# A change to a kernel

A Trainium2 kernel in raw Bass. Each change is traced through the code before it is run; then its result is given, and at the end why.

## The inputs

From the reference program:

~~~python
D_MODEL = 1024
BATCH = 1
SEQ = 256
DEPTH = 2
D_SSM = D_MODEL // 2
SSM_GROUP = 16
SSM_GROUPS = D_SSM // SSM_GROUP
SSM_STATE = 64
DT_MIN = 1e-3
DT_MAX = 1e-1
D_ATTN = D_MODEL - D_SSM
HEAD_DIM = 64
N_HEADS = D_ATTN // HEAD_DIM
MOBA_BLOCK = 256
MOBA_TOPK = 3
Q_CHUNK = 32
REL_BUCKETS = 32
REL_MAX_DIST = 128
CONV_WIDTH = 31
D_CONV = D_MODEL
FFN_HIDDEN = 2816
FFN_CONV_WIDTH = 3
N_EVEN = (DEPTH + 1) // 2
N_ODD = DEPTH // 2
EPS = 1e-6
_first_inputs = first_inputs
_narrow_inputs = first_inputs
GRID_W = 64
CTX_LEN = 256
N_MIXERS = 2
N_MLA = (DEPTH + 1) // 2
N_HYENA = DEPTH // 2
MLA_HEADS = 16
QK_NOPE = 64
QK_ROPE = 32
QK_DIM = QK_NOPE + QK_ROPE
V_HEAD = 64
Q_LORA = 512
KV_LORA = 256
ROPE_THETA = 10000.0
Q_BLOCK = 128
HY_BANDS = 16
HY_POS_DIM = 1 + 2 * HY_BANDS
HY_FILTER_HIDDEN = 64
HY_DECAY_SLOW = math.log(100.0) / 1.5
HY_DECAY_FAST = math.log(100.0) / 0.3
HY_FILTER_INIT = 0.02
D_FF = 2816
F32 = jnp.float32
_drawn_inputs = setup_inputs
def setup_inputs(seed=0):
    out = dict(first_inputs(seed))
    for name, value in second_inputs(seed + 1).items():
        if name != "x":
            out[name + "_2"] = value
    return out
def setup_inputs(seed=0):
    import zlib
    import numpy as np
    out = dict(_drawn_inputs(seed))
    spreads = {}
    factors = {'ctx_2': 8.0,
     'c_ctx_2': 8.0,
     'mod_b_2': 8.0,
     'norm_mix_g_2': 8.0,
     'norm_ffn_g_2': 22.964,
     'mla_w_dq_2': 8.0,
     'mla_g_q_2': 8.0,
     'mla_w_uq_2': 8.0,
     'mla_w_dkv_2': 6.514,
     'mla_g_kv_2': 8.0,
     'mla_w_uk_2': 8.0,
     'mla_w_uv_2': 6.418,
     'mla_w_o_2': 6.906,
     'hy_b_in_2': 8.0,
     'hy_conv_b_2': 8.0,
     'hy_f_b1_2': 4.041,
     'hy_f_freq1_2': 8.0,
     'hy_f_b2_2': 3.249,
     'hy_f_freq2_2': 8.0,
     'hy_decay_2': 4.539,
     'hy_b_out_2': 64.0,
     'ffn_conv_b_2': 61.019}
    for name, (base, spread) in spreads.items():
        noise = np.random.default_rng([zlib.crc32(name.encode()), seed]).standard_normal(out[name].shape)
        drawn = base * np.exp(spread * noise) if base else spread * noise
        out[name] = jnp.asarray(drawn.astype(out[name].dtype))
    for name, factor in factors.items():
        out[name] = (out[name] * factor).astype(out[name].dtype)
    return out
~~~

## The kernel

This version passes the check below. Parts that the changes do not touch are left out, as marked.

~~~python
from contextlib import ExitStack
import numpy as np
import concourse.bass as bass
from concourse import mybir
F32 = mybir.dt.float32
F32R = mybir.dt.float32r
BF16 = mybir.dt.bfloat16
ALU = mybir.AluOpType
ACT = mybir.ActivationFunctionType
AX_X = mybir.AxisListType.X
STOP = 99
P = 128
T = 256
D = 1024
DT = D // P
# ... lines 16 to 20 left out
SSM_G, SSM_H, SSM_P = 32, 16, 64
ST = SSM_G * SSM_P // P
UT = SSM_G * SSM_H // P
# ... lines 24 to 33 left out
PAR = [("norm_g", 32), ("mod_b", 96), ("ssm_a_re", 16), ("ssm_a_im", 16),
# ... lines 35 to 39 left out
COL, _n = {}, 0
for _name, _rows in PAR:
    COL[_name] = _n
    _n += _rows
PAR_ROWS = _n
PAR_T = -(-PAR_ROWS // P)
MOD_COLS = 384
# ... lines 47 to 52 stand in the diff
    t = np.arange(T)
    ident = np.eye(P, dtype=np.float32)
    import math
    onehot = np.zeros((33, 2 * T), np.float32)
# ... lines 57 to 67 left out
    g = (np.arange(P) // SSM_H) % 2
# ... lines 69 to 71 left out
    row, col = np.repeat(np.arange(T // 64, dtype=np.float32), 64), np.tile(np.arange(64, dtype=np.float32), T // 64)
    ar, ac = row[:, None] * inv, col[:, None] * inv
# ... lines 74 to 98 left out
        self.sem, self.n = sem, 0
# ... lines 100 to 103 left out
def build(nc, A, out):
    with ExitStack() as ctx:
# ... lines 106 to 108 left out
        def sem(name):
            if name not in names:
                names[name] = ctx.enter_context(nc.semaphore(name))
            return names[name]
# ... lines 113 to 118 left out
        hf = sb("hf", [P, DT, T])
        sq = sb("sq", [P, DT, T])
        par = sb("par", [P, PAR_T * P])
        mod = sb("mod", [P, 5, 48])
# ... lines 123 to 131 left out
        def at(off, *shape):
            n = int(np.prod(shape))
            assert off + n <= ARENA, (off, shape)
            v = arena[:, off:off + n]
            if len(shape) == 2:
                v = v.rearrange("p (a b) -> p a b", a=shape[0])
            if len(shape) == 3:
                v = v.rearrange("p (a b c) -> p a b c", a=shape[0], b=shape[1])
            return v
        HALF = DT // 2 * MOD_COLS
        START_SLOTS = 3
        mod_acc = [at(START_SLOTS * HALF + i * 2 * MOD_COLS, 2, MOD_COLS) for i in range(3)]
        ffn0 = START_SLOTS * HALF + 3 * 2 * MOD_COLS
        gate_c, up_c, gate_s, act_f = (at(ffn0 + 512 * i, 2, T) for i in range(4))
        FREE = ffn0 + 4 * 512
        mod_w = [at((0 if i < START_SLOTS else FREE - START_SLOTS * HALF) + i * HALF, DT // 2, MOD_COLS) for i in range(MOD_SLOTS)]
        xtok = at(ffn0, 2, D)
        out_tok = at(0, 2, D)
        e_re, e_im = at(FREE, ST, T), at(FREE + ST * T, ST, T)
        TAIL = FREE + 2 * ST * T
        par_raw = at(TAIL, PAR_T, P)
        c_rows = at(TAIL + PAR_T * P, P)[0:24, :]
# ... lines 154 to 164 stand in the diff
        back_a, back_b = (at(PREP + 3584 + 512 * i, 2, T) for i in range(2))
# ... lines 166 to 171 stand in the diff
        sig = at(FREE + DT * (T + TAPS - 1), 2, T)
        mean = at(FREE + DT * (T + TAPS - 1) + 512, T)
        diag = [at(ffn0 + i * P, P) for i in range(2 * PE_TAPS)]
        ctx_w = [at(i * DT * CTX_COLS, DT, CTX_COLS) for i in range(3)]
        v_mla = at(0, 2 * KEYS // T, D)
# ... lines 177 to 180 left out
        ctx_tok, w_pe_pad = at(FREE, 2, D), None
# ... lines 182 to 184 left out
        mla_mod_w = [at(FREE + i * HALF, DT // 2, MOD_COLS) for i in range(MLA_MOD_SLOTS)]
        mla_mod_acc = [at(FREE + MLA_MOD_SLOTS * HALF + i * 2 * MOD_COLS, 2, MOD_COLS) for i in range(2)]
# ... lines 187 to 189 left out
        hy_v = at(7168, 2, D)
        hy_s, hy_d = at(9216, 2, D), at(11264, 2, D)
        y_re, y_im = hy_s, hy_d
        f_re, f_im = at(13312, 2, D), at(15360, 2, D)
        decay = at(13312, D)
# ... lines 195 to 206 left out
        hy_window = hf[:].rearrange("p (a b) c -> p a (b c)", a=2)
        hy_fwd, hy_bwd = at(15360, D), at(16384, D)
        hy_tmp = at(11264 + 2 * T, T)[0:HY_HID, :]
        def mla_s(h, t):
            return hf[:].rearrange("p (a t b) c -> p a t (b c)", a=2, t=2)[:, h % 2, t, :]
# ... lines 212 to 215 left out
        bank = [ctx.enter_context(nc.psum_tensor(f"bank{i}", [P, 512], F32)) for i in range(8)]
# ... lines 217 to 224 left out
        Q = {}
# ... lines 226 to 244 left out
        LAST_FFN = 3
        MB = {0: 0, 1: MOD_BLOCKS, 3: 2 * MOD_BLOCKS, 4: 3 * MOD_BLOCKS}
# ... lines 247 to 249 left out
        def source(name, c):
            if name == "ab_in":
                return cols(A["ab_w_in"][0], c, 256)
            if name == "glu":
                return cols(A["ssm_glu_w"][0], 0, 512)
            if name == "ab_out":
                return cols(A["ab_w_out"][0], c, 256)
            if name == "cm_in":
                return cols(A["cm_w_in"][0], (c % 2) * 4 + c // 2, 256)
            if name == "cm_out":
                return cols(A["cm_w_out"][0], c, 256)
            if name == "dq":
                return cols(A["mla_w_dq_2"][0], c, 256)
            if name == "dkv" and c == 0:
                return cols(A["mla_w_dkv_2"][0], 0, 256)
            if name == "dkv":
                w = A["mla_w_dkv_2"][0].rearrange("(k p) n -> p k n", p=P)
                return [(slice(None), slice(ROPE * i, ROPE * i + ROPE), w[:, :, KVL:KVL + ROPE]) for i in range(4)] \
                    + [(slice(None), slice(P, 2 * P), w[:, :, 0:P])]
            if name == "uq":
                w = A["mla_w_uq_2"][0].rearrange("(k p) (h c) -> p k h c", p=P, h=MH)
                w = w[:, :, 8 * c:8 * c + 8, 0:NOPE] if c < 2 else w[:, :, :, NOPE:]
                return [(slice(k, k + 1), slice(None), w[:, k]) for k in range(QL // P)]
            if name == "ukv":
                return cols(A[("mla_w_uk_2", "mla_w_uv_2")[c]][0], 0, D)
            if name == "mla_out":
                return cols(A["mla_w_o_2"][0], c, 256)
            if name == "hy_in":
                return cols(A["hy_w_in_2"][0], HY[c], 256)
            if name == "hy_out":
                return cols(A["hy_w_out_2"][0], c, 256)
            raise KeyError(name)
        raw_landed = [sem(f"raw_landed{i}") for i in range(SLOTS)]
        hi_done, lo_done, chunk_done = sem("hi_done"), sem("lo_done"), sem("chunk_done")
        bank_free = sem("bank_free")
        mod_landed = [sem(f"mod_landed{i}") for i in range(MOD_SLOTS)]
        mla_mod_landed = [sem(f"mla_mod_landed{i}") for i in range(MLA_MOD_SLOTS)]
# ... lines 287 to 295 stand in the diff
        for name, n in (("ab_in", 8), ("glu", 2), ("ab_out", 4), ("ffn0", 0), ("cm_in", 8), ("cm_out", 4), ("ffn1", 0),
                        ("dq", 2), ("dkv", 3), ("uq", 6), ("ukv", 16), ("mla_out", 4), ("ffn2", 0), ("hy_in", 12), ("hy_y", 4),
                        ("hy_out", 4)):
            FILL[name] = _f
            _f += n
        def ffn_columns(f):
            if f < 2:
                return Q[f"ffn{f}"], [COL["ffn_dw_w"] + (3 * f + t) * FT for t in range(3)], None, COL["ffn_dw_b"] + f * FT, None
            w, b = COL["ffn_conv_w_2"] + (f - 2) * 6 * FT, COL["ffn_conv_b_2"] + (f - 2) * 2 * FT
# ... lines 305 to 308 left out
        def column(name, k=0):
            return lambda t, n=1: par[:, COL[name] + 8 * k + t:COL[name] + 8 * k + t + n]
        def norm_of(src, g, l=None, sh=0, kt=DT, width=D, parts=(h_hi, h_lo)):
            return dict(src=src, kt=kt, width=width, g=g, l=l, sh=sh, parts=parts)
        q_parts = (h_hi[:, 0:QL // P, :], h_lo[:, 0:QL // P, :])
        NORMS = [norm_of(x, column("norm_g", 0), 0, 0), norm_of(x, column("norm_g", 1), 0, 24),
                 norm_of(x, column("norm_g", 2), 1, 0), norm_of(hf, None), norm_of(x, column("norm_g", 3), 1, 24),
                 norm_of(x, column("final_g"), parts=None),
                 norm_of(x, column("norm_mix_g_2"), 3, 0), norm_of(ctx_t, column("norm_mix_g_2"), 2, 0, parts=(a_hi, a_lo)),
                 norm_of(c_q, column("mla_g_q_2"), kt=QL // P, width=QL, parts=q_parts)]
        for e in range(2):
            NORMS.append(norm_of(c_kv[:, :, e, :], column("mla_g_kv_2"), kt=KVL // P, width=KVL,
                                 parts=tuple(kv_part(v)[:, :, e, :] for v in (a_hi, a_lo))))
        NORMS += [norm_of(x, column("norm_ffn_g_2", 0), 3, 24), norm_of(x, column("norm_mix_g_2", 1), 4, 0),
                  norm_of(x, column("norm_ffn_g_2", 1), 4, 24), norm_of(x, column("final_g_2"), parts=None)]
        LAYER_NORM, FINAL, FINAL_2 = 3, 5, 14
        FFN_NORM = {0: 1, 1: 4, 2: 11, 3: 13}
        SQ, SCALED, H = [0], [0], [0]
        for n, v in enumerate(NORMS):
# ... lines 328 to 330 left out
            H.append(H[-1] + (pairs if n not in (FINAL, FINAL_2) else 0))
        PART = {"attention": [1, 2], "glu": [3, 4], "ssm": [5, 6], "mla_out": [7, 8, 9, 10], "hy_out": [11, 12, 13, 14]}
# ... lines 333 to 335 left out
            return v[:, 2 * p:2 * p + 2, :]
        LANDED, _seen = [], [0] * SLOTS
        for name, n in stream:
            for c in range(n):
# ... lines 340 to 345 stand in the diff
            src = src.rearrange(f"{dims} -> ({dims})") if len(src.shape) > 1 else src
            src = src.rearrange("(r k) -> r k", k=P)
            r = 0
            while r < n:
                row = COL[name] + r
                k = min(n - r, P - row % P)
                par_pieces.append((src[r:r + k, :], par_raw[row % P:row % P + k, row // P, :]))
                r += k
        @block.sync
        def _(sp):
            sp.dma_start(ident[:], A["ident"]).then_inc(sem("ident_landed"), 16)
            for i, name in enumerate(("c", "c_2", "c_ctx_2")):
                src = A[name] if len(A[name].shape) == 1 else A[name].rearrange("a b -> (a b)")
                sp.dma_start(c_rows[8 * i:8 * i + 8, :], src.rearrange("(r k) -> r k", k=P)).then_inc(sem("c_landed"), 16)
            def load(q, src, i=None):
                s = q % SLOTS
                more = 0 if i is None else 6 * i
                if q >= SLOTS:
                    sp.wait_ge(hi_done, q - SLOTS + 1 + more)
                    sp.wait_ge(lo_done, q - SLOTS + 1 + more)
                if not isinstance(src, list):
                    sp.dma_start(raw[s][:].rearrange("p (k n) -> p k n", k=src.shape[1]), src).then_inc(raw_landed[s], 16)
                    return
                kt = D // P if len(src) == 5 else QL // P
                dst = raw[s][:].rearrange("p (k n) -> p k n", k=kt)
                for ks, ns, piece in src:
                    d = dst[:, ks, ns]
                    if len(src) == 4:
                        d = d.rearrange("p o (h c) -> p (o h) c", c=piece.shape[2])
                    sp.dma_start(d, piece).then_inc(raw_landed[s], 16)
            def load_mod(m, w, block_at, kh, i=None):
                more = 0 if i is None else 6 * i
                buf, landed, _, n = MOD_HALF[m]
                if m >= n:
                    sp.wait_ge(sem("mod_used"), m - n + 1 + more)
                src = w.rearrange("(k p) n -> p k n", p=P)[:, kh * 4:(kh + 1) * 4, bass.ds(block_at * MOD_COLS, MOD_COLS)]
                sp.dma_start(buf, src).then_inc(landed, 16)
            def load_ctx_mod(b):
                if b >= 3:
                    sp.wait_ge(sem("ctx_mod_done"), b - 2)
                sp.dma_start(ctx_w[b % 3], cols(A["mod_w_2"][0], b, CTX_COLS)).then_inc(sem(f"ctx_mod_landed{b % 3}"), 16)
            def load_plain(name, c0=0, c1=None):
                for c in range(c0, dict(stream)[name] if c1 is None else c1):
                    load(Q[name] + c, source(name, c))
            def load_ffn(f, mw, b0):
                w, q = FFN[f], Q[f"ffn{f}"]
                load(q, cols(w["gate"], 0, 256))
                load(q + 1, cols(w["up"], 0, 256))
                with sp.Fori(0, 5) as i:
                    for e in range(2):
                        s = 2 * i + 1 + e
                        for j, src in enumerate((w["gate"].rearrange("(k p) n -> p k n", p=P)[:, :, bass.ds(s * 256, 256)],
                                                 w["up"].rearrange("(k p) n -> p k n", p=P)[:, :, bass.ds(s * 256, 256)],
                                                 w["down"].rearrange("(k p) n -> p k n", p=P)[:, bass.ds((s - 1) * 2, 2), :])):
                            load(q + 2 + 3 * e + j, src, i)
                            if mw is not None:
                                if e == j == 0:
                                    sp.wait_ge(sem("h_ready"), H[FFN_NORM[f] + 1])
                                m = 3 * e + j
                                load_mod(2 * b0 + m, mw, 3 * i + m // 2, m % 2, i)
                load(q + 32, rows(w["down"], FT // 2 - 1, 256))
# ... lines 407 to 421 stand in the diff
                        sp.dma_start(c_nat[:, e], A[n][0].rearrange("(t g) h p -> (g h) t p", t=UT)).then_inc(sem("bc_landed"), 16)
            sp.wait_ge(sem("bias_copied"), 16)
            sp.wait_ge(sem("h_ready"), H[1])
            for h in range(HEADS):
                if h == 4:
                    load_plain("glu")
                    for c in range(2):
                        load(Q["ab_out"] + c, source("ab_out", c))
                if h >= 4:
                    sp.wait_ge(sem("scores_used"), h - 3)
                for qt in range(2):
                    row = A["bias_copies"][h, 0:1, :]
                    skew = bass.AP(row.tensor, row.offset + T - 1 - qt * P, [[2 * T - 1, P], [1, T]])
                    sp.dma_start(sq[:, 2 * (h % 4) + qt, :], skew).then_inc(sem(f"bias_back{h // 4}"), 16)
            for c in range(2, 4):
                load(Q["ab_out"] + c, source("ab_out", c))
            load_ffn(0, A["mod_w"][1], MB[1])
            load_plain("cm_in", 0, 5)
            sp.wait_ge(sem("mod_turned"), MB[1] + MOD_BLOCKS)
            for b in range(3):
                load_ctx_mod(b)
            load_plain("cm_in", 5)
            load_plain("cm_out", 0, 2)
            load_ctx_mod(3)
            load_plain("cm_out", 2, 3)
            for b in range(4, CTX_BLOCKS):
                load_ctx_mod(b)
            load_plain("cm_out", 3)
            load_ffn(1, A["mod_w_2"][0], MB[3])
            for name in ("dq", "dkv"):
                load_plain(name)
                if name == "dq":
                    sp.wait_ge(sem("mod_used"), 2 * MB[4])
                    sp.dma_start(ctx_tok, A["ctx_2"][0].rearrange("(t p) d -> p t d", p=P)).then_inc(sem("ctx_landed"), 16)
                    for n, dst in (("rope_cos", rope_cos), ("rope_sin", rope_sin), ("turn", turn_w)):
                        sp.dma_start(dst, A[n]).then_inc(sem("rope_landed"), 16)
            for name in ("uq", "ukv", "mla_out"):
                load_plain(name)
            sp.wait_ge(sem("q_pe_ready"), 1)
            for b in range(MOD_BLOCKS):
                for kh in range(2):
                    load_mod(2 * (MB[4] + b) + kh, A["mod_w_2"][1], b, kh)
            load_ffn(2, None, None)
            load_plain("hy_in", 0, 3)
            for n, dst in (("dft", dft), ("idft", idft)):
                sp.dma_start(dst, A[n].rearrange("p (a b t) -> p a b t", a=2, b=2)).then_inc(sem("hy_landed"), 16)
            sp.dma_start(pos, A["hy_z"]).then_inc(sem("hy_landed"), 16)
            sp.dma_start(hy_w[0], A["hy_f_w1_2"][0]).then_inc(sem("hy_landed"), 16)
            sp.dma_start(hy_w[1], A["hy_f_w2_2"][0]).then_inc(sem("hy_landed"), 16)
            for i, n in enumerate(("hy_f_b1_2", "hy_f_freq1_2", "hy_f_b2_2", "hy_f_freq2_2")):
                sp.dma_start(hy_cols[0:HY_HID, i:i + 1], A[n].rearrange("a k -> k a")).then_inc(sem("hy_landed"), 16)
            sp.dma_start(hy_cols[:, 4:6], A["hy_negt"]).then_inc(sem("hy_landed"), 16)
            sp.dma_start(decay, A["hy_decay_2"][0].partition_broadcast(P)).then_inc(sem("hy_landed"), 16)
            sp.wait_ge(sem("h_ready"), H[13])
            sp.dma_start(sq[0:HY_HID].rearrange("p a b -> p (a b)"), A["hy_f_w3_2"][0]).then_inc(sem("hy_w3_landed"), 16)
            load_plain("hy_in", 3, 12)
            load_plain("hy_out")
            load_ffn(3, None, None)
            for b in range(2):
                for t in range(2):
                    sp.wait_ge(sem("out_turned"), 2 * b + t + 1)
                    sp.dma_start(out[t * P:(t + 1) * P, 512 * b:512 * b + 512], out_tok[:, t, 512 * b:512 * b + 512]).then_inc(sem("stored"), 16)
            sp.wait_ge(sem("stored"), 64)
        @block.gpsimd
        def _(pool):
            done = Count(sem("pool_chain"))
            def link(ins):
                pool.wait_ge(done.sem, done.on(ins))
# ... lines 490 to 510 left out
            for j in range(ST):
# ... lines 512 to 520 left out
                nc.gpsimd.tensor_tensor(s_[:, 1, :], back_a[:, 1, :], back_b[:, 0, :], ALU.add).then_inc(sem("state_ready"), 1)
        @block.scalar
        def _(act):
# ... lines 524 to 542 left out
            def norm_upper(n):
                v = NORMS[n]
                for p in range(v["kt"] // 2):
                    act.wait_ge(sem("scaled"), SCALED[n] + p + 1)
                    for k in range(2 * p, 2 * p + 2):
                        if v["l"] is None:
                            ins = nc.scalar.activation(v["parts"][0][:, k, :], hf[:, k, :], ACT.Copy)
                        else:
                            ins = nc.scalar.activation(v["parts"][0][:, k, :], hf[:, k, :], ACT.Identity,
                                                       bias=mod[:, v["l"], v["sh"] + k:v["sh"] + k + 1])
                    ins.then_inc(sem("upper_ready"), 1)
            def norm_x(n, ready=None):
                for p in range(DT // 2):
                    if ready is not None:
                        act.wait_ge(sem("x_ready"), ready + p + 1)
# ... lines 558 to 589 left out
            act.dma_start(A["bias_row"], bias_row).then_inc(sem("bias_out"), 16)
            hi_upto(2)
            act.wait_ge(sem("bias_out"), 16)
# ... lines 593 to 595 left out
            for c in range(8):
                q = Q["ab_in"] + c
                act.wait_ge(chunk_done, q + 1)
                src = bank[4 + (FILL["ab_in"] + c) % 2][:].rearrange("p (a b) -> p a b", a=2)
                if c < 6:
                    dst = (u_t, q_t, k_t)[c // 2][:, (c % 2) * 2:(c % 2) * 2 + 2, :]
# ... lines 602 to 609 stand in the diff
            pT = [hf[:, 4 + 2 * i:6 + 2 * i, :] for i in range(2)]
            for h in range(HEADS):
                act.wait_ge(sem("peak_ready"), h + 1)
                for qt in range(2):
                    s = hf[:, 2 * (h % 2) + qt, :]
                    k = 4 * (h % 2) + qt
                    ins = nc.scalar.activation(s, s, ACT.Exp, bias=small[:, k:k + 1], accum_out=small[:, k + 2:k + 3])
# ... lines 617 to 625 left out
            for n in range(UT):
# ... lines 627 to 631 left out
            q = Q["glu"]
            act.wait_ge(chunk_done, q + 1)
            for n in range(UT):
                c0 = COL["ssm_glu_b"] + n
                ins = nc.scalar.activation(u_t[:, n, :], half(4 + n // 2, n % 2), ACT.Sigmoid, bias=par[:, c0:c0 + 1])
# ... lines 637 to 642 left out
            projection_norm("ab_out", 1)
            def ffn(f):
                last, two = f == LAST_FFN, f >= 2
                q0, wb, wu, bb, bu_ = ffn_columns(f)
                center = 1 if two else 2
                done = f * (FT // 2)
                def step(s, q, i=None):
# ... lines 650 to 652 left out
                    for e in range(2):
                        ins = nc.scalar.activation(gate_c[:, e, :], half(4, e), ACT.Identity,
                                                   scale=par[:, bass.ds(wb[center] + 2 * s + e, 1)],
                                                   bias=par[:, bass.ds(bb + 2 * s + e, 1)])
                    ins.then_inc(sem("tap_ready"), 1)
                    yield
                    if two:
# ... lines 660 to 662 left out
                        for e in range(2):
                            ins = nc.scalar.activation(up_c[:, e, :], half(5, e), ACT.Identity,
                                                       scale=par[:, bass.ds(wu[center] + 2 * s + e, 1)],
                                                       bias=par[:, bass.ds(bu_ + 2 * s + e, 1)])
# ... lines 667 to 702 left out
            for p in range(4):
# ... lines 704 to 713 left out
                for e in range(2):
                    for t in range(PE_TAPS):
# ... lines 716 to 718 left out
                        nc.scalar.activation(diag[n], ident[:], ACT.Copy, scale=par[:, c0:c0 + 1]).then_inc(sem("diag_ready"), 1)
# ... lines 720 to 806 left out
            for j, c in enumerate(HY):
# ... lines 808 to 811 left out
                for e in range(2):
                    c0 = COL["hy_b_in_2"] + 2 * c + e
                    ins = nc.scalar.activation(z_b[j % 2][:, e, :], half(4 + fill % 2, e), ACT.Identity, bias=par[:, c0:c0 + 1])
# ... lines 815 to 845 left out
        def _(dve):
            chain = Count(sem("dve_chain"))
            def link(ins):
                dve.wait_ge(chain.sem, chain.on(ins))
# ... lines 850 to 856 left out
                    lo(nxt[0])
                    nxt[0] += 1
            nc.vector.memset(ones[:], 1.0)
            nc.vector.memset(eps[:], EPS)
# ... lines 861 to 867 stand in the diff
                last = [None, None]
                for kt in range(DT):
                    kh, e = kt // 4, kt % 2
                    buf, landed, n, _ = MOD_HALF[2 * b + kh]
                    w = buf[:, kt % 4, :]
                    c = silu_c[:, c0 + kt:c0 + kt + 1]
                    if kt % 4 == 0:
                        dve.wait_ge(landed, n + 16 * per)
                    if kt < 2:
                        ins = nc.vector.tensor_scalar(acc[:, e, :], w, c, None, ALU.mult)
                    else:
                        if last[e] is None:
                            dve.wait_ge(sem("mod_used"), 2 * b + 1 + 6 * per)
                        else:
                            chain_wait(last[e])
                        ins = nc.vector.scalar_tensor_tensor(acc[:, e, :], w, c, acc[:, e, :], ALU.mult, ALU.add)
                    if kt == DT // 2 - 1 or kt == DT - 1 and not merge:
                        ins.then_inc(sem("mod_used"), 1)
                        last[e] = None
                    else:
                        last[e] = chain.on(ins)
                if merge:
                    chain_wait(last[1])
                    nc.vector.tensor_tensor(acc[:, 0, :], acc[:, 0, :], acc[:, 1, :], ALU.add).then_inc(sem("mod_used"), 1)
# ... lines 892 to 895 left out
            for b in range(4):
                mod_block(b, 0)
            for t in range(3):
                n = min(512, PAR_ROWS - 512 * t)
                dve.wait_ge(sem("par_turned"), t + 1)
                nc.vector.tensor_copy(par[:, 512 * t:512 * t + n], bank[t][:, 0:n]).then_inc(sem("par_ready"), 1)
# ... lines 902 to 905 left out
            lr, li = (par[:, COL[n]:COL[n] + ST] for n in ("ssm_a_re", "ssm_a_im"))
# ... lines 907 to 909 left out
            def reduce_angle(dst, src, tmp):
# ... lines 911 to 915 left out
                link(nc.vector.tensor_scalar(tmp, src, float(1 / two_pi), magic, ALU.mult, ALU.add))
                link(nc.vector.tensor_scalar(tmp, tmp, magic, None, ALU.subtract))
                link(nc.vector.scalar_tensor_tensor(dst, tmp, -hi_, src, ALU.mult, ALU.add))
                link(nc.vector.scalar_tensor_tensor(dst, tmp, -mid, dst, ALU.mult, ALU.add))
                link(nc.vector.scalar_tensor_tensor(dst, tmp, -low, dst, ALU.mult, ALU.add))
# ... lines 921 to 923 left out
            link(nc.vector.tensor_scalar(r_, cols_[:, 6, :], float(np.pi / 2), None, ALU.add))
# ... lines 925 to 935 left out
            link(nc.vector.tensor_tensor(den, n0, n1, ALU.add))
            link(nc.vector.reciprocal(den, den))
            link(nc.vector.tensor_scalar(abr, abr, -1.0, None, ALU.add))
            nc.vector.tensor_tensor(n0, abr, lr, ALU.mult)
            link(nc.vector.tensor_tensor(n1, abi, li, ALU.mult))
            link(nc.vector.tensor_tensor(cr, n0, n1, ALU.add))
# ... lines 942 to 945 left out
            link(nc.vector.tensor_tensor(ci, ci, den, ALU.mult))
            dve.wait_ge(sem("bias_row_done"), 1)
            nc.vector.tensor_copy(bias_row, bank[7][0:HEADS, :]).then_inc(sem("bias_row_ready"), 1)
# ... lines 949 to 960 stand in the diff
                dve.wait_ge(sem("rstd_ready"), n + 1)
            def norm(n):
                v = NORMS[n]
                if n:
                    dve.wait_ge(sem("h_ready"), H[n])
                gain = v["g"]
                if v["l"] is not None:
                    sc = v["sh"] + 8
                    link(nc.vector.scalar_tensor_tensor(gains[:, n % 2, :], mod[:, v["l"], sc:sc + 8], 1.0, v["g"](0, DT), ALU.add, ALU.mult))
# ... lines 970 to 972 left out
                def scaled(p):
                    for k in range(2 * p, 2 * p + 2):
                        ins = nc.vector.scalar_tensor_tensor(hf[:, k, :], v["src"][:, k, :], gain(k), rstd[:], ALU.mult, ALU.mult)
                    ins.then_inc(sem("scaled"), 1)
                def lower(p):
                    dve.wait_ge(sem("upper_ready"), SCALED[n] + p + 1)
                    for k in range(2 * p, 2 * p + 2):
                        up, low = v["parts"][0][:, k, :].bitcast(F32), v["parts"][1][:, k, :]
                        if v["l"] is None:
                            ins = nc.vector.tensor_tensor(low, hf[:, k, :], up, ALU.subtract)
                        else:
                            ins = nc.vector.scalar_tensor_tensor(low, hf[:, k, :], mod[:, v["l"], v["sh"] + k:v["sh"] + k + 1], up,
                                                                 ALU.add, ALU.subtract)
                    ins.then_inc(sem("h_ready"), 1)
# ... lines 987 to 989 left out
                        scaled(p + 1)
                    lower(p)
            lo_upto(2)
# ... lines 993 to 1001 stand in the diff
                    for e, (p0, p1, op) in enumerate(((br, bi, ALU.subtract), (bi, br, ALU.add))):
                        nc.vector.tensor_tensor(b_tmp[:, 0], p0, crb, ALU.mult)
                        link(nc.vector.tensor_tensor(b_tmp[:, 1], p1, cib, ALU.mult))
                        for a in range(2):
                            r = slice(64 * a, 64 * a + 64)
                            ins = nc.vector.tensor_tensor(b_wide[r, e, :, SSM_H * a:SSM_H * a + SSM_H], b_tmp[r, 0], b_tmp[r, 1], op)
                        link(ins)
                    for e, sign in ((0, 1.0), (1, -1.0)):
                        for a in range(2):
                            ins = nc.vector.tensor_scalar(c_wide[:, e, :, SSM_P * a:SSM_P * a + SSM_P], c_nat[:, e], parity[:, a:a + 1],
                                                          sign, ALU.mult, ALU.mult)
                    ins.then_inc(sem("bc_wide"), 1)
                if c == 6:
                    for b, dst in enumerate((b_turned, c_turned)):
                        for e in range(2):
                            dve.wait_ge(sem("bc_turned"), 2 * b + e + 1)
# ... lines 1018 to 1023 stand in the diff
                nc.vector.tensor_tensor(rot_a, bu, e_re[:, j, :].unsqueeze(1).broadcast_to([P, 2, T]), ALU.mult)
                nc.vector.tensor_tensor(rot_b, bu, e_im[:, j, :].unsqueeze(1).broadcast_to([P, 2, T]), ALU.mult).then_inc(sem("bu_used"), 1)
                dve.wait_ge(sem("bu_used"), j + 1)
                n0_ = chain.on(nc.vector.tensor_tensor(rot_w[:, 0, :], rot_a[:, 0, :], rot_b[:, 1, :], ALU.add))
# ... lines 1028 to 1030 left out
                for e, n in enumerate((n0_, n1_)):
                    chain_wait(n)
                    ins = nc.vector.tensor_tensor_scan(z_buf[j % 2][:, e, :], mag[:, j:j + 1].broadcast_to([P, T]), rot_w[:, e, :],
                                                       0.0, ALU.mult, ALU.add)
# ... lines 1035 to 1039 left out
            def y_out(n):
                c0 = COL["ssm_d"] + n
                dve.wait_ge(sem("ssm_y_done"), 4 * n + 4)
                nc.vector.scalar_tensor_tensor(y_ssm[:, n, :], u_t[:, n, :], par[:, c0:c0 + 1], bank[4 + n % 2][:, 0:T],
                                               ALU.mult, ALU.add).then_inc(sem("y_ready"), 1)
            def head(h):
# ... lines 1046 to 1048 left out
                s = hf[:, 2 * (h % 2):2 * (h % 2) + 2, :]
# ... lines 1050 to 1052 left out
                nc.vector.scalar_tensor_tensor(s, bank[3][:].rearrange("p (a b) -> p a b", a=2), HD ** -0.5,
                                               sq[:, 2 * (h % 4):2 * (h % 4) + 2, :], ALU.mult, ALU.add).then_inc(sem("scores_used"), 1)
# ... lines 1055 to 1065 left out
            y_out(UT - 1)
# ... lines 1067 to 1073 left out
            for p in range(2):
                dve.wait_ge(bank_free, FILL["glu"] + p + 1)
# ... lines 1076 to 1092 left out
            def ffn(f, l, b0, c0):
                last, two = f == LAST_FFN, f >= 2
# ... lines 1095 to 1161 left out
                for k in range(DT):
# ... lines 1163 to 1168 left out
                    if k % 2:
                        ins.then_inc(sem("x_ready"), 1)
# ... lines 1171 to 1182 left out
            def final_norm(n):
                norm_rstd(n)
                for k in range(DT):
                    ins = nc.vector.scalar_tensor_tensor(x[:, k, :], x[:, k, :], NORMS[n]["g"](k), rstd[:], ALU.mult, ALU.mult)
                    if k % 2:
                        ins.then_inc(sem("x_ready"), 1)
# ... lines 1189 to 1191 left out
            def add_taps(p):
                dve.wait_ge(sem("diag_used"), 2 * PE_TAPS * (p + 1))
                h_ = hf[:, 2 * p:2 * p + 2, :]
                nc.vector.tensor_tensor(h_, h_, bank[p % 3][:].rearrange("p (a b) -> p a b", a=2), ALU.add).then_inc(sem("conv_out"), 1)
# ... lines 1196 to 1239 left out
            for p in range(4):
                dve.wait_ge(sem("ln_silu"), p + 1)
                link(nc.vector.tensor_copy(tiles_of(h_hi, p), tiles_of(hf, p)))
                nc.vector.tensor_tensor(tiles_of(h_lo, p), tiles_of(hf, p), tiles_of(h_hi, p).bitcast(F32), ALU.subtract).then_inc(sem("h_ready"), 1)
# ... lines 1244 to 1265 left out
            nc.vector.tensor_tensor(k_pe[:, 1, :], k_pe[:, 1, :], q_p[:, 0, :], ALU.add).then_inc(sem("k_pe_ready"), 1)
# ... lines 1267 to 1277 left out
            nc.vector.tensor_tensor(q_p, q_p, q_raw, ALU.add).then_inc(sem("q_pe_ready"), 1)
# ... lines 1279 to 1333 left out
            for j, c in enumerate(HY):
# ... lines 1335 to 1356 left out
                if j in HY_MLP:
# ... lines 1358 to 1363 left out
                    link(nc.vector.tensor_scalar(angle[1], bank[n][0:HY_HID, 0:T], hy_cols[0:HY_HID, 2 * n:2 * n + 1],
                                                 hy_cols[0:HY_HID, 2 * n + 1:2 * n + 2], ALU.add, ALU.mult))
                    reduce_angle(angle[0], angle[1], hy_tmp).then_inc(sem("hy_angle"), 1)
                if j in HY_TAPS:
# ... lines 1368 to 1377 left out
                    nc.vector.tensor_tensor(hy_s[:, t, :], hy_fwd, hy_bwd, ALU.add)
# ... lines 1379 to 1385 left out
            for c in range(4):
                fill = FILL["hy_y"] + c
                dve.wait_ge(sem("hy_y_done"), c + 1)
                for e in range(2):
                    k = 2 * c + e
                    c0 = COL["hy_d_bias_2"] + k
                    ins = nc.vector.scalar_tensor_tensor(z_c[:, DT + k, :], z_c[:, 2 * DT + k, :], par[:, c0:c0 + 1],
                                                         half(4 + fill % 2, e), ALU.mult, ALU.add)
# ... lines 1394 to 1409 left out
                    nc.vector.tensor_copy(out_tok[:, t, 512 * b:512 * b + 512], bank[2 * t + b][:]).then_inc(sem("out_turned"), 1)
        @block.tensor
        def _(pe):
# ... lines 1413 to 1419 stand in the diff
                        ins = nc.tensor.matmul(bank[6][:, bass.ds(column + n, 1)], ring[b % len(ring)][:, e, n * P:(n + 1) * P], ones[:, 0:1],
                                               start=(e == 0), stop=(e == parts - 1))
                ins.then_inc(sem("mod_turned"), 1)
# ... lines 1423 to 1426 left out
            for b in range(4):
                mod_turn(b, 3 * b)
# ... lines 1429 to 1436 left out
            for k in range(DT):
                for t in range(2):
                    ins = turn(bank[k // 2][:, (k % 2) * T + t * P:(k % 2) * T + (t + 1) * P], xtok[:, t, k * P:(k + 1) * P])
                if k % 2:
# ... lines 1441 to 1447 stand in the diff
                pe.wait_ge(sem("sq_ready"), SQ[n] + p + 1)
                for k in range(2 * p, 2 * p + 2):
                    ins = nc.tensor.matmul(bank[7][:, 0:T], ones[:], sq[:, k, :], start=(k == 0), stop=(k == 2 * pairs - 1))
# ... lines 1451 to 1461 left out
            def three(out_, w_parts, h_parts, first, last, swap=False, **kw):
                pairs = ((0, 0), (0, 1), (1, 0))
                for n, (a, b) in enumerate(pairs):
                    l, r = (h_parts[b], w_parts[a]) if swap else (w_parts[a], h_parts[b])
                    ins = nc.tensor.matmul(out_, l, r, start=first and n == 0, stop=last and n == 2, **kw)
# ... lines 1467 to 1484 left out
                ins.then_inc(chunk_done, 1)
            def h_of(n):
                return sem("h_ready"), [H[n] + p + 1 for p in range(NORMS[n]["kt"] // 2)]
# ... lines 1488 to 1495 stand in the diff
                        for t in range(UT):
                            ins = turn(bank[e][:, t * P:(t + 1) * P], b_wide[:, e, 4 * t:4 * t + 4, :].rearrange("p a b -> p (a b)"))
                        ins.then_inc(sem("bc_turned"), 1)
                    for e in range(2):
                        for t in range(UT):
                            ins = turn(bank[2 + e][:, t * P:(t + 1) * P], c_wide[:, e, t, :])
                        ins.then_inc(sem("bc_turned"), 1)
            for c in range(6, 8):
                q, fill = Q["ab_in"] + c, FILL["ab_in"] + c
                chunk_ready(q)
                pe.wait_ge(bank_free, fill - 1)
                for t in range(2):
                    for k in range(DT):
                        tok = slice(t * P, (t + 1) * P)
# ... lines 1510 to 1515 stand in the diff
                r = slice(32 * (j % 4), 32 * (j % 4) + 32)
                for e in range(2):
                    ins = nc.tensor.matmul(half(j % 3, e), b_turned[r, e, j // 4, :], u_t[r, j // 4, :], start=True, stop=True)
# ... lines 1519 to 1535 left out
            def head_out(h):
# ... lines 1537 to 1539 left out
                for kt in range(2):
                    for qt in range(2):
                        ins = turn(bank[6][:, kt * T + qt * P:kt * T + (qt + 1) * P], hf[:, 2 * (h % 2) + qt, kt * P:(kt + 1) * P])
# ... lines 1543 to 1547 left out
                for kt in range(2):
                    ins = nc.tensor.matmul(bank[7][r:r + 64, 0:T], v_tok[:, kt, h * HD:(h + 1) * HD], hf[:, 4 + 2 * (h % 2) + kt, :],
                                           start=(kt == 0), stop=(kt == 1))
                ins.then_inc(sem("head_done"), 1)
            pe.wait_ge(bank_free, FILL["ab_in"] + 8)
# ... lines 1553 to 1667 left out
            pe.wait_ge(sem("h_ready"), H[8])
# ... lines 1669 to 1693 left out
            pe.wait_ge(sem("h_ready"), H[11])
# ... lines 1695 to 1801 left out
            for k in range(DT):
                pe.wait_ge(sem("x_ready"), 24 + k // 2 + 1)
# ... lines 1804 to 1807 left out
def kernel(**inputs):
# ... lines 1809 to 1811 left out
    arrays, A = {}, {}
# ... lines 1813 to 1816 left out
    for name, a in list(inputs.items()) + list(tables.items()):
        a = np.ascontiguousarray(a)
        arrays["in_" + name] = a
        A[name] = nc.dram_tensor("in_" + name, a.shape, mybir.dt.from_np(a.dtype), kind="ExternalInput").ap()
    A["bias_row"] = nc.dram_tensor("bias_row", (HEADS, 2 * T), F32, kind="Internal").ap()
    A["bias_copies"] = nc.dram_tensor("bias_copies", (HEADS, P, 2 * T), F32, kind="Internal").ap()
# ... lines 1823 to 1826 left out
~~~

## The check

Each version is built for the chip and then run in the instruction-level simulator with its race detector on. The run must end, and the outputs must be finite and agree with the reference within bounds. A version can fail by a data race, a semaphore race, a deadlock, NaN or inf, wrong values, a read of memory that it has not written, or a refusal by the build. The simulator fills memory that was never written with NaN and refuses most reads of bytes that still belong to an earlier tile.

## Change 1, to the kernel above

~~~diff
--- before.py
+++ after.py
@@ -47,6 +47,7 @@
 MOD_BLOCKS = 6 * D // MOD_COLS
 MOD_SLOTS = 6
 MLA_MOD_SLOTS = 2
+FIRST_BLOCKS = 3 * D // MOD_COLS
 CTX_COLS = 256
 CTX_BLOCKS = 2 * D // CTX_COLS
 def consts():
@@ -154,11 +155,8 @@
         u_t, q_t, k_t = (at(4 * T * i, UT, T) for i in range(3))
         v_tok = at(3 * 4 * T, 2, HEADS * HD)
         PREP = 4 * 4 * T
-        b_nat = at(PREP, 2, ST, SSM_H)
-        b_wide = at(PREP + 512, 2, ST, 2 * SSM_H)
-        b_tmp = at(PREP + 1536, 2, ST, SSM_H)
-        c_nat = at(PREP + 2048, 2, UT, SSM_P)
-        c_wide = at(PREP + 2560, 2, UT, P)
+        late_mod_w = [at(PREP + i * HALF, DT // 2, MOD_COLS) for i in range(MLA_MOD_SLOTS)]
+        late_mod_acc = [at(PREP + MLA_MOD_SLOTS * HALF + i * 2 * MOD_COLS, 2, MOD_COLS) for i in range(2)]
         rot_a, rot_b, rot_w = (at(PREP + 512 * i, 2, T) for i in range(3))
         z_buf = [at(PREP + 1536 + 512 * i, 2, T) for i in range(2)]
         s_buf = [at(PREP + 2560 + 512 * i, 2, T) for i in range(2)]
@@ -166,6 +164,10 @@
         b_turned = at(TAIL, 2, UT, P)
         c_turned = at(TAIL + 1024, 2, UT, P)
         y_ssm = at(TAIL + 2048, UT, T)
+        b_nat, c_nat = at(TAIL + 2048, 2, ST, SSM_H), at(TAIL + 2560, 2, UT, SSM_P)
+        b_tmp = at(TAIL + 1024, 2, ST, SSM_H)
+        b_wide = hf[:, 0:4, :].rearrange("p (e a) (b c) -> p e (a b) c", e=2, c=2 * SSM_H)
+        c_wide = hf[:, 4:8, :].rearrange("p (e a) (b c) -> p e (a b) c", e=2, c=P)
         hot = at(TAIL + 2048, 2 * T)[0:33, :]
         bias_row = at(TAIL + 2560, 2 * T)[0:HEADS, :]
         padded = at(FREE, DT, T + TAPS - 1)
@@ -287,9 +289,11 @@
         MOD_HALF, _n_ = [], {}
         for m in range(2 * 4 * MOD_BLOCKS):
             j, stage = m % (2 * MOD_BLOCKS), m // (2 * MOD_BLOCKS)
-            n = (START_SLOTS, MOD_SLOTS, MOD_SLOTS, MLA_MOD_SLOTS)[stage]
-            buf, landed = ((mla_mod_w, mla_mod_landed) if stage == 3 else (mod_w, mod_landed))
-            key = (stage == 3, j % n)
+            late = stage == 0 and j >= 2 * FIRST_BLOCKS
+            n = MLA_MOD_SLOTS if late else (START_SLOTS, MOD_SLOTS, MOD_SLOTS, MLA_MOD_SLOTS)[stage]
+            two = late or stage == 3
+            buf, landed = ((late_mod_w if late else mla_mod_w, mla_mod_landed) if two else (mod_w, mod_landed))
+            key = (two, j % n)
             _n_[key] = _n_.get(key, 0) + 16
             MOD_HALF.append((buf[j % n], landed[j % n], _n_[key], n))
         FILL, _f = {}, 0
@@ -340,6 +344,8 @@
                 src = None if name.startswith("ffn") else source(name, c)
                 _seen[len(LANDED) % SLOTS] += 16 * (len(src) if isinstance(src, list) else 1)
                 LANDED.append(_seen[len(LANDED) % SLOTS])
+        def sums_of(b):
+            return late_mod_acc if FIRST_BLOCKS <= b < MOD_BLOCKS else mla_mod_acc if b >= MB[4] else mod_acc
         par_pieces = []
         for name, n in PAR:
             src, dims = A[name], " ".join("abcd"[:len(A[name].shape)])
@@ -407,15 +413,22 @@
                 if mw is not None:
                     for kh in range(2):
                         load_mod(2 * b0 + 30 + kh, mw, 15, kh)
-            for b in range(MOD_BLOCKS):
+            for b in range(FIRST_BLOCKS):
                 for kh in range(2):
                     load_mod(2 * b + kh, A["mod_w"][0], b, kh)
                     if b == kh == 1:
                         sp.dma_start(xtok, A["x"][0].rearrange("(t p) d -> p t d", p=P)).then_inc(sem("x_landed"), 16)
-            for c in range(8):
-                load(Q["ab_in"] + c, source("ab_in", c))
-                if c == 2:
-                    sp.wait_ge(sem("mod_turned"), MOD_BLOCKS)
+            load_plain("ab_in", 0, 3)
+            sp.wait_ge(sem("mod_turned"), FIRST_BLOCKS)
+            sp.wait_ge(sem("x_ready"), DT // 2)
+            for b in range(FIRST_BLOCKS, MOD_BLOCKS):
+                for kh in range(2):
+                    load_mod(2 * b + kh, A["mod_w"][0], b, kh)
+                c = b - FIRST_BLOCKS
+                if c < 5:
+                    load_plain("ab_in", c + 3, c + 4)
+                if c == 0:
+                    sp.wait_ge(sem("bias_out"), 16)
                     for e, n in enumerate(("ssm_b_re", "ssm_b_im")):
                         sp.dma_start(b_nat[:, e], A[n][0].rearrange("(j a) p h -> (a p) j h", a=2)).then_inc(sem("bc_landed"), 16)
                     for e, n in enumerate(("ssm_c_re", "ssm_c_im")):
@@ -602,8 +615,8 @@
                 else:
                     dst = v_tok[:, :, (c - 6) * 256:(c - 5) * 256]
                 if c == 0:
-                    act.wait_ge(sem("mod_used"), 2 * MOD_BLOCKS)
-                    act.wait_ge(sem("mod_turned"), MOD_BLOCKS)
+                    act.wait_ge(sem("mod_used"), 2 * FIRST_BLOCKS)
+                    act.wait_ge(sem("mod_turned"), FIRST_BLOCKS)
                 nc.scalar.activation(dst, src, ACT.Copy).then_inc(bank_free, 1)
                 hi_upto(q + 3)
             sT = hf[:].rearrange("p (b c) t -> p b c t", c=2)
@@ -861,7 +874,7 @@
             nc.vector.memset(zeros[:], 0.0).then_inc(sem("const_ready"), 1)
             def mod_block(b, c0, i=None, merge=False):
                 per = 0 if i is None else i
-                ring = mla_mod_acc if b >= MB[4] else mod_acc
+                ring = sums_of(b)
                 acc = ring[b % len(ring)]
                 if b >= len(ring):
                     dve.wait_ge(sem("mod_turned"), b - len(ring) + 1 + 3 * per)
@@ -949,12 +962,13 @@
             for b in range(4):
                 dve.wait_ge(sem("x_turned"), b + 1)
                 nc.vector.tensor_copy(x[:, 2 * b:2 * b + 2, :], bank[b][:].rearrange("p (a b) -> p a b", a=2)).then_inc(sem("x_ready"), 1)
-            def mod_out(l, b, name, row):
+            def mod_out(l, b, name, row, first=0, last=48):
                 dve.wait_ge(sem("mod_turned"), b)
-                link(nc.vector.tensor_tensor(mod[:, l, :], bank[6][:, 0:48], par[:, COL[name] + row:COL[name] + row + 48], ALU.add))
-            for b in range(4, MOD_BLOCKS):
+                bias = par[:, COL[name] + row + first:COL[name] + row + last]
+                link(nc.vector.tensor_tensor(mod[:, l, first:last], bank[6][:, first:last], bias, ALU.add))
+            for b in range(4, FIRST_BLOCKS):
                 mod_block(b, 0)
-            mod_out(0, MOD_BLOCKS, "mod_b", 0)
+            mod_out(0, FIRST_BLOCKS, "mod_b", 0, 0, 24)
             def norm_rstd(n):
                 dve.wait_ge(sem("std_ready"), n + 1)
                 nc.vector.reciprocal(rstd[:], std[:]).then_inc(sem("rstd_ready"), 1)
@@ -993,9 +1007,11 @@
             norm(0)
             for c in range(8):
                 lo_upto(Q["ab_in"] + c + 3)
-                if c == 0:
+                mod_block(FIRST_BLOCKS + c, 0, merge=True)
+                if c == 1:
                     dve.wait_ge(sem("bc_landed"), 64)
                     dve.wait_ge(sem("parity_landed"), 16)
+                    dve.wait_ge(sem("h_ready"), H[1])
                     crb, cib = (v.unsqueeze(2).broadcast_to([P, ST, SSM_H]) for v in (cr, ci))
                     br, bi = b_nat[:, 0], b_nat[:, 1]
                     link(nc.vector.memset(b_wide, 0.0))
@@ -1018,6 +1034,7 @@
                             ins = nc.vector.tensor_copy(dst[:, e], bank[2 * b + e][:].rearrange("p (a b) -> p a b", a=UT))
                     ins.then_inc(sem("bc_ready"), 1)
             dve.wait_ge(bank_free, FILL["ab_in"] + 8)
+            mod_out(0, MOD_BLOCKS, "mod_b", 0, 24, 48)
             def ssm_tile(j):
                 dve.wait_ge(sem("bu_ready"), j + 1)
                 bu = bank[j % 3][:].rearrange("p (a b) -> p a b", a=2)
@@ -1413,7 +1430,7 @@
             def turn(out_, in_, n=P):
                 return nc.tensor.transpose(out_, in_, ident[0:n, 0:n])
             def mod_turn(b, column, i=None, parts=2):
-                ring = mla_mod_acc if b >= MB[4] else mod_acc
+                ring = sums_of(b)
                 pe.wait_ge(sem("mod_used"), 2 * b + 2 + (0 if i is None else 6 * i))
                 for n in range(3):
                     for e in range(parts):
@@ -1441,7 +1458,7 @@
                     ins.then_inc(sem("x_turned"), 1)
             pe.wait_ge(sem("tab_landed"), 48)
             nc.tensor.matmul(bank[7][0:HEADS, :], tab[:], hot, start=True, stop=True).then_inc(sem("bias_row_done"), 1)
-            for b in range(4, MOD_BLOCKS):
+            for b in range(4, FIRST_BLOCKS):
                 mod_turn(b, 3 * b)
             def norm_pair(n, p):
                 pairs = NORMS[n]["kt"] // 2
@@ -1488,8 +1505,13 @@
             def part_of(*names):
                 return sem("part_ready"), [v for name in names for v in PART[name]]
             norm_sum(0)
+            def late_turn(c):
+                b = FIRST_BLOCKS + c
+                mod_turn(b, 3 * b, parts=1)
             for c in range(6):
                 feature_chunk(Q["ab_in"] + c, FILL["ab_in"] + c, DT, h_hi, h_lo, staged=None if c else h_of(0))
+                if c:
+                    late_turn(c - 1)
                 if c == 4:
                     pe.wait_ge(sem("bc_wide"), 1)
                     for e in range(2):
@@ -1510,6 +1532,8 @@
                         ins = three(half(4 + fill % 2, t), w_at(q, k, DT, 0, 256), (h_hi[:, k, tok], h_lo[:, k, tok]),
                                     k == 0, k == DT - 1, swap=True)
                 ins.then_inc(chunk_done, 1)
+                late_turn(c - 1)
+            late_turn(7)
             def bu(j):
                 if j >= 3:
                     pe.wait_ge(sem("bu_used"), j - 2)
~~~

### Trace

**Step 1. Hunks in order.**
- FIRST_BLOCKS = 3·1024/384 = 8. MOD_BLOCKS = 16 and HALF = 1536.
- Arena: late_mod_w and late_mod_acc go in at PREP. The old b_nat, b_wide, b_tmp, c_nat and c_wide leave PREP.
- New places: b_nat, c_nat and b_tmp sit above TAIL; b_wide and c_wide become views of hf.
- MOD_HALF: halves 16..31 use two late slots on mla_mod_landed.
- `sums_of` picks the accumulator ring.
- SP: blocks 0..7, ab_in 0..2, two waits, then blocks 8..15 interleaved with ab_in 3..7; the b/c loads now wait for bias_out.
- ACT c == 0: thresholds drop to 16 and 8.
- DVE: mod_block uses `sums_of`; mod_out takes a column range; block 8+c runs inside the ab_in loop with merge; the b/c work moves to c == 1; a second mod_out fills columns 24:48.
- PE: mod_turn uses `sums_of`; blocks 4..7 turn early; late_turn is spread over the chunks.

**Step 2. Arena.** mod_w slots 0..2 cover 0..4608, mod_acc 4608..6912, xtok 6912..8960. PREP = 4096, so late_mod_w covers 4096..7168 and late_mod_acc 7168..8704. Do live bytes get overwritten? SP first executes `sp.wait_ge(sem("mod_turned"), FIRST_BLOCKS)`, after which PE has read every early sum and DVE every early weight, and `sp.wait_ge(sem("x_ready"), DT // 2)`, after which xtok has been transposed and copied out. The late sums are written only after late weights land, hence after both waits. v_tok ends at 4096, so ACT's copies stay clear of the late slots.

**Step 3. TAIL and hf views.** b_nat at TAIL+2048 replaces hot, and c_nat at TAIL+2560 replaces bias_row. `sp.wait_ge(sem("bias_out"), 16)` follows the DMA that reads bias_row, itself filled from the matmul that read hot. b_tmp at TAIL+1024 overlies par_raw, which DVE's par_turned waits have retired, and c_turned, which DVE writes only at c == 6 after waiting for bc_turned. b_wide takes hf tiles 0..3 as [128,2,16,32] and c_wide takes tiles 4..7 as [128,2,4,128]; both merges have even strides. hf is still norm 0's scratch, and `dve.wait_ge(sem("h_ready"), H[1])` closes that: h_ready follows upper_ready and the last lower read.

**Step 4. Landed counts.** Half 16 has j = 16, slot 0, key (True, 0), count 16; half 18 gets 32; half 31 is slot 1, count 128. Stage 3 continues the same key and semaphores, so its expectations start after 128. Stage 0's first 16 halves give the three mod_w slots 6, 5 and 5 landings, and later stages add to those same keys. Counts agree.

**Step 5. mod_used and merge.** With merge, kt = 3 increments mod_used, kt = 7 joins the chain, and the final add increments again, so each block still gives two. PE waits for 2b+2 and, with parts=1, reads acc[:,0] after the add. Ring reuse: block 10 waits for mod_turned ≥ 9, the turn of block 8, which used the same acc[0].

**Step 6. Bank 6.** The first mod_out reads columns 0:24 and is linked before block 8 starts on DVE; late_turn(0) needs mod_used ≥ 18, so that read and PE's write are ordered. A late matmul's start flag clears has_written bits but keeps data, as the Trainium skill's PSUM page states, so finished columns survive. The second mod_out waits for mod_turned ≥ 16 and precedes the DVE head work that leads to PE's later bank 6 transposes.

**Step 7. SP against DVE, first trips.** b = 8: halves 16 and 17 wait for mod_used 15 and 16, both reached by the early blocks. Then ab_in 3 loads, then bias_out, which ACT issues with only `hi_upto(2)` before its wait. DVE c = 0 runs `lo_upto(Q["ab_in"] + c + 3)` and then block 8. b = 9: halves 18 and 19 wait for 17 and 18, which block 8 supplies; ab_in 4 follows. The middle trips proceed likewise: b = 12 loads ab_in 7.

**Step 8. Last trips.** Does the weight lookahead need a chunk that SP loads only after the late blocks? SP's load order is ab_in, glu, ab_out, and `load` waits by q, so glu 0 is q = 8. Glu is loaded at h == 4 of the bias loop, after the entire b loop. The body of lo_upto is partly left out; its argument is c + 3.
- If the bound is inclusive, DVE at c = 5 needs lo of chunk 8 before block 13. mod_used is then 26 (blocks through 12). SP's half 28 waits for 28-2+1 = 27, which only block 13 can give.
- If the bound is exclusive, DVE at c = 6 calls lo_upto(9), again reaching chunk 8, before block 14. mod_used is 28. SP's half 30 waits for 29, which only block 14's first half can give.

Either way DVE needs glu 0's raw bytes, and SP cannot issue glu 0 until DVE finishes a later block.

**Step 9. Can something else release it?** lo subtracts a rounded upper part from the raw chunk, so it needs the raw load directly or through hi_done; ACT's `hi_upto(q + 3)` at c = 5 or 6 likewise runs into chunk 8. No other printed queue loads glu. Before the change SP had no mod_used wait after ab_in; it went through bias_copied, H[1] and four unguarded bias loads to `load_plain("glu")`, so the lookahead was satisfied. SP even loads two ab_out chunks before its first scores_used wait, which suits a lookahead reaching q = 10.

**Step 10. PE in the same loop.** late_turn(c-1) follows chunk c and needs DVE iteration c-1. Block 8+c needs late_turn(c-2), after chunk c-1. This adds no cycle; PE merely stalls at a late turn when DVE stops. bc_wide comes at DVE c = 1, well before PE's c == 4.

**Step 11. Weighing.** Memory reuse, counts and PSUM order close. The cycle of step 8 does not: DVE waits for glu 0, SP waits for mod_used, and the missing increment sits behind DVE's wait. It holds under both readings of the bound and on every schedule; only an unseen cap in lo_upto would avoid it. The forecast is that the run will stop in the ab_in loop with DVE and SP waiting on each other.

Verdict before the run: it deadlocks (chance of passing: 7 in 100).

### Result

The version deadlocked.

~~~text
DeadlockException: Deadlock detected!
simulate(): machine quiescent with 22 timeline(s) still parked — deadlock:
  Core 0: SP waits for DVE, DVE waits for ACT, ACT waits for SP.
  The program has branches, so an instruction said to be still to come may never run.
  Core 0: SP is stuck at I-136 (DMACopy, kernel.py:388): mod_used (Sem117) is 26 and must be >= 27. DVE I-3244 (TensorScalarPtr, kernel.py:896) would add 1, but comes 5 instructions after I-3236, where DVE is stuck; 53 more instructions would add to it.
  Core 0: DVE is stuck at I-3236 (TensorTensor, kernel.py:867): hi_
~~~

## Trying a fix

Step 8 found this fault; its inclusive case is the one that ran. SP's I-136 is half 28, waiting for `mod_used` 27 at 26; DVE's I-3236 precedes block 13's increment. The cut `hi_` likely names `hi_done`, and ACT likely waits there for glu's unissued load.

~~~diff
--- before.py
+++ after.py
@@ -428,4 +428,8 @@
                 if c < 5:
                     load_plain("ab_in", c + 3, c + 4)
+                if c == 5:
+                    load_plain("glu")
+                if c == 6:
+                    load_plain("ab_out", 0, 1)
                 if c == 0:
                     sp.wait_ge(sem("bias_out"), 16)
@@ -438,7 +442,5 @@
             for h in range(HEADS):
                 if h == 4:
-                    load_plain("glu")
-                    for c in range(2):
-                        load(Q["ab_out"] + c, source("ab_out", c))
+                    load_plain("ab_out", 1, 2)
                 if h >= 4:
                     sp.wait_ge(sem("scores_used"), h - 3)
~~~

Glu is issued before half 28 and `ab_out` 0 before half 30, so the lookahead at c = 5 and c = 6 has its raw chunks. At c = 7 no half ahead of `ab_out` 1's load waits for block 15, so `ab_out` 1 may stay at h == 4. Load order and landed counts are unchanged. The risks are the slot waits in `load`, which need only earlier chunks, and a fault in the new overlays that the deadlock hid. A pass is likely. Chance of passing: 83 in 100.

The patched version passed the check.

The pass confirms that issuing glu before half 28 and `ab_out` 0 before half 30 cures the deadlock; the patched version was not run on a chip. With the inclusive bound the lookahead at c = 6 ends at chunk 9, which is `ab_out` 0. `ab_out` 1 is chunk 10, first asked for at c = 7, and no half ahead of its load waits for block 15. So by the printed order moving glu alone is not enough and moving `ab_out` 0 is needed too, though no run tested the two loads apart. The `likely` remarks on ACT's side rest on left-out lines. The change's interleaving is kept.

## Why change 1 failed

The rule comes from the code: SP's queue must issue a load before a wait that needs it. In the passing kernel no `mod_used` wait stood on SP between ab_in 7 and glu, and the first four heads' bias loads needed no scores. A chip would hang too (not run), by the same unsatisfiable waits; the Trainium skill's page on debugging hangs lists these as a cause.

The trace in hindsight. Step 8 decided it with its inclusive reading. It rested on the left-out body of `lo_upto`; the message settles that the bound is inclusive and that no cap keeps it below chunk 8. Step 9 has two false phrases. "no mod_used wait after ab_in": `load_ffn(0, ...)` waits on it later; none stood between ab_in and glu. "four unguarded bias loads": four heads of two `qt` each give eight DMAs. Neither touches the cycle. The repair leaves the arena and count choices of steps 2 to 6 in place, and the patched version passes.

To carry over. When loads with a slot-reuse wait are interleaved into a queue, check how far the consumers' lookahead reaches past the last interleaved chunk, and whether each chunk it reaches is issued before any wait that those same consumers satisfy only after they have that chunk.
